# A change to a kernel

A Trainium2 kernel in raw Bass. Each change is traced through the code before it is run; then its result is given, and at the end why.

## The inputs

From the reference program:

~~~python
D_MODEL = 1024
BATCH = 1
SEQ = 1024
DEPTH = 2
DEC_BATCH = 1
DEC_SEQ = 32
PAST_LEN = 2048
CHUNK = 64
A_HEADS = 4
A_HEAD_DIM = 64
A_WIDTH = A_HEADS * A_HEAD_DIM
A_CHUNK = 128
B_HEADS = 8
B_KV_HEADS = 2
HEAD_DIM = 64
B_WIDTH = B_HEADS * HEAD_DIM
B_KV_WIDTH = B_KV_HEADS * HEAD_DIM
IDX_HEADS = 4
IDX_DIM = 64
TOPK_MAX = 256
Q_BLOCK = 128
ROPE_THETA = 10000.0
C_GROUPS = 4
C_WIDTH = 256
CONV_WIDTH = 31
MIX_WIDTH = A_WIDTH + B_WIDTH + C_WIDTH
D_FF = -(-(8 * D_MODEL) // (3 * 256)) * 256
N_MOD = 6
EPS = 1e-6
IN_SIZES = (2 * A_WIDTH, B_WIDTH, B_KV_WIDTH, B_KV_WIDTH, IDX_HEADS * IDX_DIM, IDX_DIM, IDX_HEADS, 2 * C_WIDTH)
N_IN = 2 * A_WIDTH + B_WIDTH + 2 * B_KV_WIDTH + IDX_HEADS * IDX_DIM + IDX_DIM + IDX_HEADS + 2 * C_WIDTH
kernel_name = 'hybrid_streaming_encoder_step'
_drawn_inputs = setup_inputs
def setup_inputs(seed: int = 0) -> dict:
    key = jax.random.key(seed)
    kk = jax.random.split(key, 26)
    nrm = lambda k, shape, s: jax.random.normal(k, shape, jnp.float32) * s
    return {
        'x_prompt': nrm(kk[0], (BATCH, SEQ, D_MODEL), 1.0),
        'x_sample': nrm(kk[1], (DEC_BATCH, DEC_SEQ, D_MODEL), 1.0),
        'cache_k': nrm(kk[2], (DEPTH, DEC_BATCH, PAST_LEN, B_KV_HEADS, HEAD_DIM), 1.0),
        'cache_v': nrm(kk[3], (DEPTH, DEC_BATCH, PAST_LEN, B_KV_HEADS, HEAD_DIM), 1.0),
        'cache_kidx': nrm(kk[4], (DEPTH, DEC_BATCH, PAST_LEN, IDX_DIM), 1.0),
        'state_conv': nrm(kk[5], (DEPTH, DEC_BATCH, CONV_WIDTH - 1, C_WIDTH), 0.5),
        'c_prompt': nrm(kk[6], (BATCH, D_MODEL), 1.0),
        'c_sample': nrm(kk[7], (DEC_BATCH, D_MODEL), 1.0),
        'w_ada': nrm(kk[8], (DEPTH, D_MODEL, N_MOD * D_MODEL), 0.5 * D_MODEL ** -0.5),
        'b_ada': nrm(kk[9], (DEPTH, N_MOD * D_MODEL), 0.01),
        'g_norm1': 1.0 + nrm(kk[10], (DEPTH, D_MODEL), 0.01),
        'g_norm2': 1.0 + nrm(kk[11], (DEPTH, D_MODEL), 0.01),
        'w_in': nrm(kk[12], (DEPTH, D_MODEL, N_IN), D_MODEL ** -0.5),
        'w_spatial': nrm(kk[13], (DEPTH, A_HEADS, A_CHUNK, A_CHUNK), A_CHUNK ** -0.5),
        'b_spatial': 1.0 + nrm(kk[14], (DEPTH, A_HEADS, A_CHUNK), 0.1),
        'w_dw': nrm(kk[15], (DEPTH, CONV_WIDTH, C_WIDTH), CONV_WIDTH ** -0.5),
        'b_dw': nrm(kk[16], (DEPTH, C_WIDTH), 0.01),
        'g_cnorm': 1.0 + nrm(kk[17], (DEPTH, C_WIDTH), 0.01),
        'w_out': nrm(kk[18], (DEPTH, MIX_WIDTH, D_MODEL), MIX_WIDTH ** -0.5),
        'w_gate': nrm(kk[19], (DEPTH, D_MODEL, D_FF), D_MODEL ** -0.5),
        'w_up': nrm(kk[20], (DEPTH, D_MODEL, D_FF), D_MODEL ** -0.5),
        'w_down': nrm(kk[21], (DEPTH, D_FF, D_MODEL), D_FF ** -0.5),
        'g_final': 1.0 + nrm(kk[22], (D_MODEL,), 0.01),
    }
def setup_inputs(seed=0):
    import zlib
    import numpy as np
    out = dict(_drawn_inputs(seed))
    spreads = {}
    factors = {'b_ada': 3.325,
     'g_norm1': 4.915,
     'g_norm2': 8.0,
     'b_spatial': 3.802,
     'b_dw': 8.0,
     'g_cnorm': 8.0,
     'g_final': 5.646}
    for name, (base, spread) in spreads.items():
        noise = np.random.default_rng([zlib.crc32(name.encode()), seed]).standard_normal(out[name].shape)
        drawn = base * np.exp(spread * noise) if base else spread * noise
        out[name] = __import__('jax').numpy.asarray(drawn.astype(out[name].dtype))
    for name, factor in factors.items():
        out[name] = (out[name] * factor).astype(out[name].dtype)
    return out
~~~

## The kernel

This version passes the check below. Parts that the changes do not touch are left out, as marked.

~~~python
from contextlib import ExitStack
import numpy as np
import concourse.bass as bass
from concourse import mybir
ALU = mybir.AluOpType
ACT = mybir.ActivationFunctionType
AX = mybir.AxisListType
F32 = mybir.dt.float32
F32R = mybir.dt.float32r
BF16 = mybir.dt.bfloat16
U32 = mybir.dt.uint32
P = 128
D = 1024
KD = D // P
SEQ, DEC, PAST = 1024, 32, 2048
TOK = SEQ + DEC
# ... lines 17 to 19 left out
QB = SEQ // P
# ... lines 21 to 32 left out
SEARCHED = list(range(2, QB))
WIDTHS = [(i + 1) * P for i in SEARCHED] + [SAMPLE_KEYS]
# ... lines 35 to 46 left out
L_UNITS = [(i, b, c, min(512, (i + 1) * P - c)) for i in range(QB) for b in range(4) for c in range(0, (i + 1) * P, 512)]
S_UNITS = [(i, kb) for i in range(QB) for kb in range(i + 1)]
N_L, N_S = len(L_UNITS), len(S_UNITS)
ORDER = [u for i in range(-1, QB) for u in
# ... lines 51 to 74 left out
assert sum(SEARCH_AFTER.values()) == BITS
assert sum(SEARCH_IN.values()) + sum(len(at) for at in SEARCH_BEHIND.values()) == BITS
# ... lines 77 to 85 left out
TILE = TOK * 4
# ... lines 87 to 93 left out
class Signal:
    def __init__(self, sem, per_layer, first=0):
        self.sem, self.per_layer, self.first = sem, per_layer, first
    def at(self, l, n):
        assert not isinstance(n, int) or isinstance(l, int) or n + self.first > 0
        return l * self.per_layer + (n + self.first)
def build(nc, a, o):
    a, o = dict(a), dict(o)
    with ExitStack() as ctx:
        def signal(name, per_layer, first=0):
            return Signal(ctx.enter_context(nc.semaphore(name)), per_layer, first)
        base = nc.sbuf_base + (-nc.sbuf_base) % 64
        end = nc.sbuf_usable_end
        def place(name, off, shape, dt):
            size = int(np.prod(shape[1:])) * (2 if dt == BF16 else 4)
            assert base + off + size <= end, (name, base + off + size - end)
            return nc.alloc_sbuf_tensor_at(name, shape, dt, offset=base + off)
        X_O = 0
        H_O = X_O + KD * TILE
        RING_O = H_O + 2 * KD * (TILE + 8)
        R_O = RING_O + 5 * 4096
        x = place("x", X_O, [P, KD, TOK], F32)
        h_hi = place("h_hi", H_O, [P, KD, TOK], F32R)
        h_lo = place("h_lo", H_O + KD * TILE, [P, KD, TOK], F32R)
        u_hi = place("u_hi", H_O, [P, KD, TOK + 2], F32R)
        u_lo = place("u_lo", H_O + KD * (TILE + 8), [P, KD, TOK + 2], F32R)
        mix = place("mix", H_O, [P, KD, TOK], F32)
        W_O = H_O + KD * TILE
# ... lines 122 to 127 stand in the diff
        cy = place("cy", X_O + 4 * TILE, [P, 2, TOK], F32)
        sg = place("sg", X_O + 4 * TILE + 2 * HPW * 4, [P, TOK], F32)
        wsp = place("wsp", X_O + 5 * TILE + 2 * HPW * 4, [P, 4, P], F32)
        assert X_O + 5 * TILE + 2 * HPW * 4 + 2048 <= H_O
        w_raw = place("w_raw", RING_O, [P, KD, P], F32)
        w_hi = [place(f"w_hi{s}", RING_O + 4096 * (1 + s), [P, KD, P], F32R) for s in range(2)]
# ... lines 134 to 139 stand in the diff
        CW_O = R_O + 2 * HPW * 4
        cw = [place(f"cw{s}", CW_O + s * 4096, [P, 8, P], F32) for s in range(CONV_SLOTS)]
        kic = place("kic", CW_O + 8192, [P, PAST], F32)
        assert CW_O + CONV_SLOTS * 4096 <= R_O + 6 * TILE
        qi = place("qi", R_O + 6 * TILE, [P, 2, TOK], F32)
        ki = place("ki", R_O + 8 * TILE, [P, TOK], F32)
        notsel = place("notsel", R_O + 6 * TILE, [P, SC_AT[-1]], BF16)
        SC_O = R_O + 9 * TILE
        score = place("score", SC_O, [P, SC_AT[-1]], F32)
        kcache = place("kcache", SC_O, [P, PAST], F32)
        vcache = place("vcache", SC_O + PAST * 4, [P, PAST // P, 2, P], F32)
        Z_O = SC_O + SC_AT[-1] * 4
        ada_row = [place(f"ada_row{s}", Z_O + s * 2048, [2, 4 * P], F32) for s in range(2)]
        swapped = place("swapped", Z_O, [P, TOK], F32)
        wiT = place("wiT", Z_O + ZB, [P, TOK], F32)
        co = place("co", Z_O + ZB, [P, SEQ // CB + 1, CB], F32)
        st_tmp = place("st_tmp", Z_O + ZB, [P, TOK], F32)
        rank = place("rank", Z_O, [P, SEQ], F32)
        rank_samp = place("rank_samp", SC_O, [P, SAMPLE_KEYS], F32)
        CS_O = Z_O + 2 * ZB
        cossin = place("cossin", CS_O, [P, 2, TOK], F32)
        negmax = place("negmax", CS_O, [P, 8, P], F32R)
        recip = place("recip", CS_O + 4096, [64, 2, 512], F32)
        ada_later = [place(f"ada_later{s}", X_O + s * 4096, [P, D], F32) for s in range(ADA_SLOTS)]
        ada_junk = place("ada_junk", X_O + ADA_SLOTS * 4096, [P, D], F32)
# ... lines 165 to 167 left out
        sq = [place(f"sq{s}", H_O + (KD + 5 + s) * TILE, [P, TOK], F32) for s in range(2)]
        sumsq = place("sumsq", H_O + (KD + 7) * TILE, [P, TOK], F32)
        sq2 = [place("sq2_0", Z_O + ZB, [P, TOK], F32), place("sq2_1", CS_O, [P, TOK], F32)]
        sumsq2 = place("sumsq2", CS_O + TILE, [P, TOK], F32)
        hf = [place(f"hf{s}", R_O + (4 + s) * TILE, [P, TOK], F32) for s in range(4)]
        m_hi = place("m_hi", R_O, [P, KD, TOK], F32R)
        m_lo = place("m_lo", R_O + KD * TILE, [P, KD, TOK], F32R)
        a_hi = place("a_hi", R_O, [P, GROUPS[0], TOK], F32R)
        a_lo = place("a_lo", R_O + GROUPS[0] * TILE, [P, GROUPS[0], TOK], F32R)
        gate_f = place("gate_f", R_O + 2 * GROUPS[0] * TILE, [P, TOK], F32)
        act_f = place("act_f", R_O + (2 * GROUPS[0] + 1) * TILE, [P, TOK], F32)
        at = [CS_O + 2 * TILE]
# ... lines 180 to 188 left out
        ones_r = small("ones_r", [P, P], F32R)
        neg_ident = small("neg_ident", [P, 4, P], BF16)
# ... lines 191 to 195 left out
        wi = small("wi", [P, QB + 1, 4], F32)
# ... lines 197 to 219 left out
        ps = ctx.enter_context(nc.psum_tensor("ps", [P, 8, 512], F32))
# ... lines 221 to 233 left out
        DMA = 16
# ... lines 235 to 238 left out
        vec_loaded = signal("vec_loaded", DMA)
        rot_loaded = signal("rot_loaded", DMA)
        wsp_loaded = signal("wsp_loaded", DMA)
# ... lines 242 to 252 left out
        ada_loaded = [signal(f"ada_loaded{s}", 24 * DMA) for s in range(2)]
# ... lines 254 to 265 left out
        w_loaded = signal("w_loaded", STRIPS * DMA)
# ... lines 267 to 276 left out
        kv_rot = signal("kv_rot", 5)
        ki_twice = signal("ki_twice", DMA)
        ki_stored = signal("ki_stored", DMA)
        kv_stored = signal("kv_stored", 2 * DMA)
# ... lines 281 to 283 left out
        kic_loaded = signal("kic_loaded", 2 * DMA)
# ... lines 285 to 289 left out
        x_saved = signal("x_saved", DMA, -DMA)
        x_back = [signal(f"x_back{s}", 4 * DMA) for s in range(2)]
        hp_edges = signal("hp_edges", 1)
        state_loaded = signal("state_loaded", 2 * DMA)
        hp_ready = signal("hp_ready", 2)
        hp_turned = signal("hp_turned", 2)
        cy_ready = signal("cy_ready", 2)
        conv_stored = signal("conv_stored", 2 * DMA)
        cw_loaded = [signal(f"cw_loaded{s}", CONV_LOADS // CONV_SLOTS * DMA) for s in range(CONV_SLOTS)]
        cw_used = signal("cw_used", CONV_LOADS)
        conv_taken = signal("conv_taken", CONV_LOADS // 2)
        gated = signal("gated", 2)
        st_mean = signal("st_mean", 5)
        st_cent = signal("st_cent", 5)
        st_sq = signal("st_sq", 5)
        st_var = signal("st_var", 5)
        st_rstd = signal("st_rstd", 5)
        st_done = signal("st_done", 5)
        av_stored = signal("av_stored", DMA)
        vaug_ones = signal("vaug_ones", 1)
        vn_turned = signal("vn_turned", 2)
# ... lines 311 to 316 stand in the diff
        s_ready = signal("s_ready", N_L)
        s_taken = signal("s_taken", N_L)
        nm_ready = signal("nm_ready", QB + 1)
        st_ready = signal("st_ready", N_S + N_SS)
        p_ready = signal("p_ready", N_S + N_SS)
        pv_used = signal("pv_used", N_S + N_SS)
        recip_ready = signal("recip_ready", QB + 1)
        o_taken = signal("o_taken", QB + 1)
        kv_cached = signal("kv_cached", 3 * DMA)
        ss_ready = signal("ss_ready", N_SL)
        ss_taken = signal("ss_taken", N_SL)
        c_ready = signal("c_ready", 2)
        m_hi_ready = signal("m_hi_ready", KD)
        m_ready = signal("m_ready", KD)
        x_mixed = signal("x_mixed", KD)
        gate_scaled = signal("gate_scaled", FF, 1)
        up_scaled = signal("up_scaled", FF, 1)
        silu_ready = signal("silu_ready", FF)
        act_ready = signal("act_ready", FF)
# ... lines 336 to 344 left out
        assert G_ADA[-1] + 2 * GROUPS[-1] + 1 == 48
        DOTS = [(n, i, c, min(512, (i + 1) * P - c), hp) for n, i in enumerate(SEARCHED)
                for c in range(0, (i + 1) * P, 512) for hp in range(2)]
        assert len(DOTS) == N_DOTS
        samp_chunks = SAMPLE_CHUNKS
        def settle(eng):
            eng.sem_inc(carried.sem, 1)
        def keep_warm(n, bank):
            for _ in range(n):
                nc.tensor.matmul(ps[:, bank, :], notsel_diag[:], neg_ident[:], start=True, stop=True)
# ... lines 355 to 357 left out
        def _(sp):
# ... lines 359 to 365 left out
            def load_later(n0, n1):
                for n in range(n0, n1):
                    if n >= ADA_SLOTS:
                        sp.wait_ge(later_used.sem, n - ADA_SLOTS + 1)
                    settle(sp)
                    sp.dma_start(ada_later[n % ADA_SLOTS][:], a["w_ada"][DEPTH - 1, ADA_FIRST + n]).then_inc(later_loaded[n % ADA_SLOTS].sem, 16)
            for l in range(DEPTH):
                def load_strip(j, src, nk=KD):
                    sp.wait_ge(w_ready.sem, w_ready.at(l, j))
                    settle(sp)
                    sp.dma_start(w_raw[:, 0:nk, :], src).then_inc(w_loaded.sem, 16)
                def load_ada(m, slot):
                    sp.wait_ge(ada_used.sem, ada_used.at(l, m - 1))
                    settle(sp)
# ... lines 380 to 384 left out
                settle(sp)
# ... lines 386 to 393 left out
                for j in range(IN_STRIPS):
# ... lines 395 to 402 left out
                    if j == S_QI1:
                        sp.wait_ge(h_even.sem, h_even.at(l, KD // 2))
                        sp.wait_ge(h_odd.sem, h_odd.at(l, KD // 2))
                        settle(sp)
                        for e in range(2):
                            sp.dma_start(kic[64 * e:64 * e + 64, :], a["kidx"][l]).then_inc(kic_loaded.sem, 16)
                    if j == S_QI1 + 1:
                        sp.wait_ge(idx_rot.sem, idx_rot.at(l, 1))
                        sp.dma_start(ki[64:128, :], ki[0:64, :]).then_inc(ki_twice.sem, 16)
                        settle(sp)
# ... lines 413 to 416 left out
                        settle(sp)
# ... lines 418 to 423 left out
                    if j == 9:
                        sp.wait_ge(hp_ready.sem, hp_ready.at(l, 2))
                        settle(sp)
                        sp.dma_start(o["cp"][l], hp[:, :, HP0 + SEQ - CW + 1:HP0 + SEQ]).then_inc(conv_stored.sem, 16)
                        sp.dma_start(o["cs"][l], hp[:, :, HPW - CW + 1:HPW]).then_inc(conv_stored.sem, 16)
                        sp.wait_ge(dots_ready.sem, dots_ready.at(l, N_DOTS + 5))
                        settle(sp)
                        for n in range(2, 4):
                            load_conv(n)
                    if 10 <= j <= 12:
                        for n in range(4 * (j - 9), 4 * (j - 8)):
                            load_conv(n)
                    if j == S_Q2:
                        sp.wait_ge(kv_rot.sem, kv_rot.at(l, 1))
                        settle(sp)
                        sp.dma_start(o["k"][l], k[:]).then_inc(kv_stored.sem, 16)
                        sp.dma_start(o["v"][l], vT[:]).then_inc(kv_stored.sem, 16)
                    if j == S_Q3:
                        sp.wait_ge(st_done.sem, st_done.at(l, ST_SAMPLED + 1))
                        settle(sp)
                        sp.dma_start(o["av"][l], gv[:, :, SEQ:TOK]).then_inc(av_stored.sem, 16)
# ... lines 445 to 450 stand in the diff
                if l == 0:
                    load_later(ADA_STRIPS, ADA_STRIPS + 3)
                else:
                    for d in range(4):
                        bring_back(d)
                sp.wait_ge(sel_ready.sem, sel_ready.at(l, NSRCH))
                settle(sp)
                sp.dma_start(kcache[:], a["kcache"][l]).then_inc(kv_cached.sem, 16)
                sp.wait_ge(v_ones.sem, v_ones.at(l, 1))
                settle(sp)
                for n in range(2):
                    sp.dma_start(vcache[:, :, n, 0:HD], a["vcache"][l, :, :, n]).then_inc(kv_cached.sem, 16)
                load_strip(FIRST_OUT + 1, a["w_out"][l, 1])
                if l == 0:
                    load_later(ADA_STRIPS + 3, ADA_LATER)
                    sp.wait_ge(later_used.sem, ADA_LATER)
# ... lines 467 to 472 stand in the diff
                def load_gate(n):
                    if l == 0:
                        if n == 0:
                            sp.wait_ge(pv_used.sem, pv_used.at(l, N_S + N_SS))
                        else:
                            sp.wait_ge(gate_used.sem, n)
                        settle(sp)
                        sp.dma_start(ada_gate[0][:], a["w_ada"][DEPTH - 1, 48 - KD + n]).then_inc(gate_loaded.sem, 16)
                for j in range(2, OUT_STRIPS):
                    load_strip(FIRST_OUT + j, a["w_out"][l, j])
                    load_gate(j - 2)
                for e in range(2):
                    load_strip(FIRST_FF + e, a["w_up"][l, 0, e])
                    load_gate(KD - 2 + e)
                for g, nf in enumerate(GROUPS):
                    if g:
                        for e in range(2):
                            load_strip(G_STRIP[g] + e, a["w_up"][l, G_BLOCK[g], e])
# ... lines 491 to 510 left out
        def _(pool):
            for l in range(DEPTH):
                def split_lo(j, slot):
                    pool.wait_ge(w_hi_ready.sem, w_hi_ready.at(l, j + 1))
                    nc.gpsimd.tensor_tensor(w_lo[slot][:], w_raw[:], w_hi[slot][:].bitcast(F32), ALU.subtract)\
                        .then_inc(w_ready.sem, 1)
                def rotate(n):
# ... lines 518 to 523 left out
                    nc.gpsimd.tensor_tensor(dst, dst, swapped[0:rows, :], ALU.add).then_inc((idx_rot if n < 3 else kv_rot).sem, 1)
# ... lines 525 to 530 left out
                for kk in range(1, KD, 2):
                    pool.wait_ge(h_hi_ready.sem, h_hi_ready.at(l, kk + 1))
                    nc.gpsimd.tensor_tensor(h_lo[:, kk, :], hf[kk % 4][:], h_hi[:, kk, :].bitcast(F32), ALU.subtract)\
# ... lines 534 to 540 left out
                for j in range(2, IN_STRIPS):
                    split_lo(j, j % 2)
                    if j - 2 in STATS_IN:
                        scale(STATS_IN[j - 2])
                    if j - 2 in ROTATED:
                        rotate(ROTATED.index(j - 2))
                    if j == S_QI1 + 2:
                        pool.wait_ge(wsp_loaded.sem, wsp_loaded.at(l, 16))
                        settle(pool)
                        nc.gpsimd.affine_select(out=wsp[:], in_=wsp[:], compare_op=ALU.is_ge, fill=0.0, base=0,
                                                pattern=[[0, 4], [1, P]], channel_multiplier=-1).then_inc(wsp_masked.sem, 1)
                    if j - 2 in (S_CG0, S_CG1):
                        m = (S_CG0, S_CG1).index(j - 2)
                        pool.wait_ge(z_act.sem, z_act.at(l, COPIED.index(j - 2) + 1))
                        for dst, t0, n in ((HP0, 0, SEQ), (HPS, SEQ, DEC)):
                            last = nc.gpsimd.tensor_tensor(hp[:, m, dst:dst + n], hp[:, m, dst:dst + n], sg[:, t0:t0 + n], ALU.mult)
                        last.then_inc(hp_ready.sem, 1)
                scale(STATS_IN[S_Q2])
                rotate(6)
                rotate(7)
                pool.wait_ge(w_used.sem, w_used.at(l, IN_STRIPS))
# ... lines 562 to 570 stand in the diff
                with pool.Fori(0, (STRIPS - FIRST_OUT - 2) // 2) as n:
                    for e in range(2):
                        split_lo(n * 2 + (FIRST_OUT + 2 + e), e)
        @block.scalar
        def _(act):
            def power(dst, src, exponent, bias, scale, view=lambda v: v):
                nc.scalar.activation(view(dst), src, ACT.Ln, bias=bias, scale=scale)
                act.drain()
                return nc.scalar.activation(dst, dst, ACT.Exp, scale=exponent)
            def square(kk, e, into=sq):
                nc.scalar.activation(into[e][:], x[:, kk, :], ACT.Square).then_inc(sq_ready.sem, 1)
            def find_rstd(l):
                nc.scalar.preload_act_table_set(LN_EXP)
                act.wait_ge(rms_summed.sem, rms_summed.at(l, 1))
                for at in (ps[:, 6:8, :], ps[:, 5, 0:DEC]):
                    nc.scalar.activation(at, at, ACT.Ln, bias=eps[:, 0:1], scale=1.0 / D)
                act.drain()
                for at in (ps[:, 6:8, :], ps[:, 5, 0:DEC]):
                    last = nc.scalar.activation(at, at, ACT.Exp, scale=-0.5)
                last.then_inc(rstd_ready.sem, 1)
            def norm(l):
# ... lines 592 to 594 left out
                for kk in range(KD):
# ... lines 596 to 601 left out
                    if kk % 2:
                        act.drain()
                        last = nc.scalar.copy(h_hi[:, kk, :], hf[kk % 4][:])
                    last.then_inc(h_hi_ready.sem, 1)
            def split_hi(l, j, slot):
# ... lines 607 to 611 left out
                nc.scalar.copy(w_hi[slot][:], w_raw[:]).then_inc(w_hi_ready.sem, 1)
# ... lines 613 to 618 left out
            def ada_row_out(n):
# ... lines 620 to 622 left out
                nc.scalar.copy(ada_row[n % 2][:], ps[0:2, n % 2, :]).then_inc(ada0_row.sem, 1)
# ... lines 624 to 638 left out
            for l in range(DEPTH):
# ... lines 640 to 672 left out
                def turned(m):
                    act.wait_ge(vn_turned.sem, vn_turned.at(l, m + 1))
                    if m == 1:
                        act.wait_ge(sp_ready.sem, sp_ready.at(l, 1))
                    nc.scalar.copy(vnat[:, 0:QB, :], ps[:, 6:8, :])
                    nc.scalar.copy(vnat[0:DEC, QB, :], ps[0:DEC, 5, 0:P]).then_inc(vn_ready.sem, 1)
                searched = 0
                for j in range(IN_STRIPS):
                    bank = strip_bank(j)
                    if j == S_KIW:
                        act.wait_ge(w_used.sem, w_used.at(l, j + 1))
                        nc.scalar.copy(as3(wiT[64:68, :]), ps[64:68, bank:bank + NT, 0:TW]).then_inc(wi_rows.sem, 1)
                    if j in COPIED:
                        act.wait_ge(w_used.sem, w_used.at(l, j + 1))
                        if j in (S_CA0, S_CA1):
# ... lines 688 to 690 left out
                            nc.scalar.copy(hp[:, m, HP0:HP0 + 2 * TW].rearrange("p (a b) -> p a b", a=2), ps[:, bank:bank + 2, 0:TW])
                            nc.scalar.copy(hp[:, m, HP0 + 2 * TW:HP0 + SEQ], ps[:, bank + 2, 0:SEQ - 2 * TW])
                            nc.scalar.copy(hp[:, m, HPS:HPW], ps[:, bank + 2, SEQ - 2 * TW:TW]).then_inc(z_act.sem, 1)
# ... lines 694 to 697 left out
                        elif j == S_V:
                            nc.scalar.copy(as3(vT[:]), tiles3(bank)).then_inc(z_act.sem, 1)
# ... lines 700 to 704 left out
                    if j == S_AU1:
                        nc.scalar.preload_act_table_set(LN_EXP)
                    for n in range(*PAIRS_IN.get(j + 1, (0, 0))):
                        relu_step(n, 2, DOTS[n][3])
                    if j + 1 == SAMPLE_IN:
                        for c in range(5):
                            if c >= 1:
                                act.wait_ge(samp_sum.sem, samp_sum.at(l, c))
                            relu_step(N_DOTS + c, 1, samp_chunks[c][1])
                    if j in STATS_IN:
                        deviation(STATS_IN[j])
                    if j + 1 in STATS_IN:
                        square_centred(STATS_IN[j + 1])
                    if j == IN_STRIPS - 1:
                        turned(0)
                    if j in SEARCH_AFTER:
                        with act.Fori(searched, searched + SEARCH_AFTER[j]) as b:
                            count(b, [n for n in ON_ACT if n < PSRCH])
# ... lines 723 to 728 stand in the diff
                    nc.scalar.copy(vaug[:, 0:QB, n, 0:HD],
                                   ps[:, 6:8, :].rearrange("p a (b n d) -> p (a b) n d", n=2, d=HD)[:, :, n, :])
                    last = nc.scalar.copy(vaug[0:DEC, QB, n, 0:HD], ps[0:DEC, 5, HD * n:HD * n + HD])
                last.then_inc(v_ready.sem, 1)
                for m in range(2):
# ... lines 734 to 739 stand in the diff
                        nc.scalar.copy(m_hi[:, kk, :], mix[:, kk, :]).then_inc(m_hi_ready.sem, 1)
                def reciprocals(i, units, bank, w):
                    act.wait_ge(pv_used.sem, pv_used.at(l, units))
                    nc.scalar.activation(recip[:, :, 0:w], ps[64:128, bank:bank + 2, 0:w], ACT.Ln)
                    act.drain()
                    nc.scalar.activation(recip[:, :, 0:w], recip[:, :, 0:w], ACT.Exp, scale=-1.0)\
                        .then_inc(recip_ready.sem, 1)
                def exponentials(t, rows, bank, w):
                    act.wait_ge(st_ready.sem, st_ready.at(l, t + 1))
                    if t >= 2:
                        act.wait_ge(pv_used.sem, pv_used.at(l, t - 1))
                    nc.scalar.activation(probs[t % 2][0:rows, :, 0:w], ps[0:rows, bank:bank + 2, 0:w], ACT.Exp, scale=HD ** -0.5)\
                        .then_inc(p_ready.sem, 1)
                for t, (i, kb) in enumerate(S_UNITS):
                    if kb == 0:
                        for _ in range(SEARCH_IN.get(i + 1, 0)):
                            count(searched, [PSRCH])
                            searched += 1
                    exponentials(t, P, PLACE["S", t], 512)
                    if kb in SEARCH_BEHIND.get(i, ()):
                        count(searched, [PSRCH])
                        searched += 1
                    if kb == i:
                        reciprocals(i, t + 1, 2, 512)
                assert searched == 2 * BITS
                act.wait_ge(gated.sem, gated.at(l, 2))
                mixed_hi(M_ORDER[0:2])
                for t, (c, w) in enumerate(SAMPLE_CHUNKS):
                    rows = min(P, w)
                    exponentials(N_S + t, rows, SAMPLE_PAIRS[t % 2], w // rows * P)
                mixed_hi(M_ORDER[2:4])
                reciprocals(QB, N_S + N_SS, 3, P)
                act.wait_ge(o_taken.sem, o_taken.at(l, QB + 1))
# ... lines 773 to 792 left out
                for g, nf in enumerate(GROUPS):
                    with act.Fori(0, nf) as f:
# ... lines 795 to 802 left out
                        nc.scalar.copy(a_hi[:, f, :], act_f[:]).then_inc(a_hi_ready.sem, 1)
# ... lines 804 to 815 left out
        def _(pe):
# ... lines 817 to 866 left out
            for l in range(DEPTH):
# ... lines 868 to 874 left out
                def dots(n):
# ... lines 876 to 878 left out
                    for e in range(2):
                        r = slice(64 * e, 64 * e + 64)
                        last = nc.tensor.matmul(ps[:, 6 + e, 0:w], qi[r, pr, i * P:(i + 1) * P], ki[r, c:c + w], start=True, stop=True)
                    last.then_inc(dots_ready.sem, 1)
                def sample_dots(c):
# ... lines 884 to 887 left out
                    settle(pe)
                    for e in range(2):
                        r = slice(64 * e, 64 * e + 64)
                        keys = kic[r, 512 * c:512 * c + 512] if c < 4 else ki[r, SEQ:TOK]
                        last = nc.tensor.matmul(ps[r, 6, 0:w], qi_samp[r, :], keys, start=True, stop=True)
# ... lines 893 to 900 left out
                def convolve(n):
# ... lines 902 to 909 left out
                    settle(pe)
# ... lines 911 to 940 left out
                for j in range(IN_STRIPS):
# ... lines 942 to 970 left out
                    if j == S_QI1:
                        pe.wait_ge(mod_ready.sem, mod_ready.at(l, 1))
                        settle(pe)
                        for b in range(QB + 1):
                            n = P if b < QB else DEC
# ... lines 976 to 981 left out
                for m in range(2):
# ... lines 983 to 987 left out
                    for c in range(QB):
# ... lines 989 to 997 left out
                    for c in range(QB):
                        nc.tensor.matmul(ps[:, c // 2, (c % 2) * 256:(c % 2 + 1) * 256], vnat[:, c, :],
                                         wsp[:, 2 * m:2 * m + 2, :], start=True, stop=True)
                    nc.tensor.matmul(ps[:, 4, 0:2 * DEC], vnat[0:DEC, QB, :], wsp[0:DEC, 2 * m:2 * m + 2, 0:DEC],
                                     start=True, stop=True).then_inc(sp_ready.sem, 1)
                for c in range(QB):
                    nc.tensor.transpose(ps[:, 6 + c // 4, (c % 4) * P:(c % 4 + 1) * P], vT[:, c * P:(c + 1) * P], ident)
                nc.tensor.transpose(ps[0:DEC, 5, 0:P], vT[:, SEQ:TOK], ident).then_inc(v_turned.sem, 1)
                pe.wait_ge(sp_taken.sem, sp_taken.at(l, 2))
                pe.wait_ge(kv_rot.sem, kv_rot.at(l, 5))
                def masked(i, kb):
                    return i in SEARCHED or kb == i
                def selection(i, c0, w):
                    if i in SEARCHED:
                        s0 = SC_AT[SEARCHED.index(i)]
                        return notsel[:, s0 + c0:s0 + c0 + w]
                    assert c0 == i * P
                    return notsel_diag[:]
                def pair_free(unit):
                    if unit in IN_PLACE_BEFORE:
# ... lines 1018 to 1023 stand in the diff
                    bank = PLACE["L", s]
                    if i in SEARCHED and (b, c) == (0, 0):
# ... lines 1026 to 1038 stand in the diff
                    if kb == 0:
# ... lines 1040 to 1053 stand in the diff
                    if kb == 0 and i >= 1:
                        pe.wait_ge(o_taken.sem, o_taken.at(l, i))
                    pe.wait_ge(p_ready.sem, p_ready.at(l, t + 1))
                    for n in range(2):
                        last = nc.tensor.matmul(ps[:, 2 + n, :], vaug[:, kb, n, :], probs[t % 2][:, n, :], start=(kb == 0),
                                                stop=(kb == i))
                    last.then_inc(pv_used.sem, 1)
                late = None
                for at, (kind, n) in enumerate(ORDER):
                    if at == 1:
                        pe.wait_ge(v_ready.sem, v_ready.at(l, 1))
                    if kind == "L":
                        logits(n)
                    else:
                        st(n)
                    if late is not None:
                        pv(late)
                    late = n if kind == "S" else None
                pv(late)
# ... lines 1073 to 1075 left out
                pe.wait_ge(p_ready.sem, p_ready.at(l, N_S))
                settle(pe)
                for c, (c0, w) in enumerate(SAMPLE_CHUNKS):
# ... lines 1079 to 1083 left out
                    for n in range(2):
                        r = slice(64 * n, 64 * n + 64)
# ... lines 1086 to 1091 left out
                def sst(t):
# ... lines 1093 to 1095 left out
                    if t == 0:
                        keep_warm(WARM_SAMPLED, 7)
                        pe.wait_ge(nm_ready.sem, nm_ready.at(l, QB + 1))
                    if t >= 2:
                        pe.wait_ge(p_ready.sem, p_ready.at(l, N_S + t - 1))
                        settle(pe)
                    for kb in range(w // rows):
                        cols = slice(kb * P, (kb + 1) * P)
                        key0 = c0 + kb * rows
                        for n in range(2):
                            r = slice(64 * n, 64 * n + 64)
                            keys = kcache[r, key0:key0 + rows] if c0 < PAST else k[r, SEQ:TOK]
                            nc.tensor.matmul(ps[0:rows, bank + n, cols], keys, q[r, :, SEQ:TOK], start=(kb == 0), stop=False)
                    for kb in range(w // rows):
                        cols = slice(kb * P, (kb + 1) * P)
                        key0 = sample_at + c0 + kb * rows
# ... lines 1112 to 1114 left out
                    for n in range(2):
                        last = nc.tensor.matmul(ps[0:rows, bank + n, 0:w // rows * P], ones_r[:, 0:rows],
                                                negmax[:, n, :].unsqueeze(1).to_broadcast([P, w // rows, P]), start=False, stop=True)
                    last.then_inc(st_ready.sem, 1)
                def spv(t):
                    c0, w = SAMPLE_CHUNKS[t]
                    rows = min(P, w)
                    if t == 0:
                        pe.wait_ge(o_taken.sem, o_taken.at(l, QB))
                    pe.wait_ge(p_ready.sem, p_ready.at(l, N_S + t + 1))
                    for kb in range(w // rows):
                        for n in range(2):
                            vals = vcache[:, c0 // P + kb, n, :] if c0 < PAST else vaug[0:DEC, QB, n, :]
                            last = nc.tensor.matmul(ps[:, 3 + n, 0:P], vals, probs[(N_S + t) % 2][0:rows, n, kb * P:(kb + 1) * P],
                                                    start=(c0 + kb == 0), stop=(c0 >= PAST))
                    last.then_inc(pv_used.sem, 1)
# ... lines 1131 to 1136 left out
                pe.wait_ge(o_taken.sem, o_taken.at(l, QB + 1))
# ... lines 1138 to 1167 left out
        def _(dve):
            def norm(l, final=False):
# ... lines 1170 to 1183 left out
                for kk in range(KD + 2):
# ... lines 1185 to 1196 left out
                    if not final and kk >= 2 and kk % 2 == 0:
                        dve.wait_ge(h_hi_ready.sem, h_hi_ready.at(l, kk - 1))
                        for c, (t0, t1) in enumerate(((0, SEQ), (SEQ, TOK))):
                            last = nc.vector.scalar_tensor_tensor(
                                out=h_lo[:, kk - 2, t0:t1], in0=hf[(kk - 2) % 4][:, t0:t1], scalar=mod[:, 0, kk - 2, c:c + 1],
                                in1=h_hi[:, kk - 2, t0:t1].bitcast(F32), op0=ALU.add, op1=ALU.subtract)
# ... lines 1203 to 1241 left out
            nc.vector.tensor_copy(ones_r[:], ones)
            for b in range(4):
                nc.vector.tensor_scalar(neg_ident[:, b, :], ident, -BIG, None, ALU.mult)
# ... lines 1245 to 1265 left out
            for l in range(DEPTH):
# ... lines 1267 to 1360 left out
                def centre(s):
                    dve.wait_ge(st_mean.sem, st_mean.at(l, s + 1))
                    for src, _, mean in stat_parts(s):
                        last = nc.vector.tensor_tensor(src, src, mean, ALU.subtract)
# ... lines 1365 to 1387 left out
                settle(dve)
                for j in range(IN_STRIPS):
# ... lines 1390 to 1399 left out
                    elif j in (S_Q0, S_Q1, S_Q2, S_Q3):
                        rotate(bank, P, q[:, j - S_Q0, :], (kv_rot, j - S_Q0 + 1))
                    if j == S_QI1:
# ... lines 1403 to 1405 left out
                        nc.vector.tensor_copy(wi[:, 0:QB, :], ps[:, 6, 0:4 * QB].rearrange("p (b h) -> p b h", h=4))
                        nc.vector.tensor_copy(wi[0:DEC, QB, :], ps[0:DEC, 6, 4 * QB:4 * QB + 4])
                        dve.drain()
                        for r, h in enumerate((0, 2, 1, 3)):
                            nc.vector.tensor_copy(wcol[DEC * r:DEC * (r + 1), :], wi[0:DEC, QB, h:h + 1])
# ... lines 1411 to 1431 left out
                    if j == 6:
                        for sn, i in enumerate(SEARCHED):
# ... lines 1434 to 1458 left out
                assert searched == BITS
                def gate_rows(m):
                    dve.wait_ge(sp_ready.sem, sp_ready.at(l, m + 1))
                    for e in range(2):
                        r = slice(64 * e, 64 * e + 64)
                        bias = vec[r, V_BS + P * m:V_BS + P * (m + 1)]
                        prod = ps[r, 0:4, :].rearrange("p a (b e t) -> p (a b) e t", e=2, t=P)[:, :, e, :]
                        nc.vector.tensor_tensor(mix[r, m, 0:SEQ].rearrange("p (c t) -> p c t", t=P), prod,
                                                bias.unsqueeze(1).to_broadcast([64, QB, P]), ALU.add)
# ... lines 1468 to 1471 left out
                dve.wait_ge(kv_rot.sem, kv_rot.at(l, 5))
# ... lines 1473 to 1497 left out
                def spread(n, of):
                    nc.vector.scalar_tensor_tensor(out=negmax[:, 0:n, :], in0=ident.unsqueeze(1).to_broadcast([P, n, P]), scalar=-1.0,
# ... lines 1500 to 1515 left out
                for i in range(QB - 1):
# ... lines 1517 to 1520 left out
                    if i < NSRCH - 1:
                        assert i < 2 or SC_AT[i] >= WIDTHS[i]
# ... lines 1523 to 1529 left out
                    if i + 1 == QB - 1:
                        assert searched == 2 * BITS
                        finish_search(PSRCH, NSRCH)
                        select(PSRCH, rank_samp, lambda: diagonals(QB - 1)).then_inc(sel_ready.sem, 1)
                    else:
                        diagonals(i + 1)
                    if i == 1:
                        dve.wait_ge(ki_stored.sem, ki_stored.at(l, 16))
                        settle(dve)
# ... lines 1539 to 1543 left out
                output(QB - 2, 2, P, (QB - 2) * P, (QB - 1) * P)
                if l == 0:
                    modulate_later(ADA_STRIPS, half)
                output(QB - 1, 2, P, (QB - 1) * P, QB * P)
# ... lines 1548 to 1554 left out
                dve.wait_ge(st_ready.sem, st_ready.at(l, N_S))
                spread(2, smax_s[:, :, N_SL])
                def mixed_lo(rows):
                    for kk in rows:
                        dve.wait_ge(m_hi_ready.sem, m_hi_ready.at(l, max(M_ORDER.index(kk) + 1, 2)))
                        nc.vector.tensor_tensor(m_lo[:, kk, :], mix[:, kk, :], m_hi[:, kk, :].bitcast(F32), ALU.subtract)\
# ... lines 1561 to 1565 left out
                output(QB, 3, DEC, SEQ, TOK)
# ... lines 1567 to 1579 left out
                settle(dve)
# ... lines 1581 to 1584 left out
                nc.vector.tensor_tensor(u_lo[:, :, TOK:TOK + 2], mod[:, 3, :, :], u_hi[:, :, TOK:TOK + 2].bitcast(F32), ALU.subtract)
                with dve.Fori(0, KD // 2) as d:
                    for e in range(2):
# ... lines 1588 to 1591 left out
                        for c, (t0, t1) in enumerate(((0, SEQ), (SEQ, TOK))):
                            last = nc.vector.scalar_tensor_tensor(
                                out=u_lo[:, d * 2 + e, t0:t1], in0=x[:, d * 2 + e, t0:t1], scalar=gain[:, 1, d * 2 + e, c:c + 1],
                                in1=u_hi[:, d * 2 + e, t0:t1].bitcast(F32), op0=ALU.mult, op1=ALU.subtract)
# ... lines 1596 to 1605 left out
                for g, nf in enumerate(GROUPS):
                    with dve.Fori(0, nf) as f:
# ... lines 1608 to 1620 left out
                        nc.vector.tensor_tensor(a_lo[:, f, :], act_f[:], a_hi[:, f, :].bitcast(F32), ALU.subtract)\
# ... lines 1622 to 1648 left out
def kernel(**inputs):
# ... lines 1650 to 1665 left out
    def strips(w, kb):
        return w.reshape(DEPTH, kb, P, -1, P).transpose(0, 3, 2, 1, 4)
# ... lines 1668 to 1674 left out
    assert vec.shape[2] == V_COLS
# ... lines 1676 to 1735 left out
~~~

## The check

Each version is built for the chip and then run in the instruction-level simulator with its race detector on. The run must end, and the outputs must be finite and agree with the reference within bounds. A version can fail by a data race, a semaphore race, a deadlock, NaN or inf, wrong values, a read of memory that it has not written, or a refusal by the build. The simulator fills memory that was never written with NaN and refuses most reads of bytes that still belong to an earlier tile.

## Change 1, to the kernel above

~~~diff
--- before.py
+++ after.py
@@ -122,6 +122,11 @@
         vaug = place("vaug", W_O, [P, QB + 1, 2, P], F32)
         PT_O = W_O + (QB + 1) * 2 * P * 4
         vnat = place("vnat", PT_O, [P, QB + 1, P], F32)
+        k_lo = place("k_lo", PT_O + 4608, [P, SEQ], F32R)
+        k_two = [place(f"k_two{n}", PT_O + 4608 + 4096 * (1 + n), [P, SEQ], F32R) for n in range(2)]
+        q_two = {i: place(f"q_two{i}", off, [P, 2, 4, P], F32R) for i, off in
+                 [(2, PT_O + 4608 + 3 * 4096), (3, PT_O)] + [(i, X_O + 4 * TILE + (i - 4) * 4096) for i in range(4, QB)]}
+        assert PT_O + 4608 + 4 * 4096 <= RING_O
         gv = place("gv", X_O, [P, 2, TOK], F32)
         gu = place("gu", X_O + 2 * TILE, [P, 2, TOK], F32)
         hp = place("hp", X_O + 4 * TILE, [P, 2, HPW], F32)
@@ -134,6 +139,7 @@
         w_lo = [place(f"w_lo{s}", RING_O + 4096 * (3 + s), [P, KD, P], F32R) for s in range(2)]
         w_ada0 = [place(f"w_ada0_{s}", o, [P, 4, D], F32) for s, o in enumerate((H_O, H_O + 16384, H_O + 32768, R_O))]
         q = place("q", R_O, [P, 4, TOK], F32)
+        q_lo = place("q_lo", R_O, [P, 4, TOK], F32R)
         k = place("k", R_O + 4 * TILE, [P, TOK], F32)
         vT = place("vT", R_O + 5 * TILE, [P, TOK], F32)
         hT = place("hT", R_O, [P, 2, HPB, CB], F32)
@@ -311,6 +317,12 @@
         vn_ready = signal("vn_ready", 2)
         sp_ready = signal("sp_ready", 2)
         sp_taken = signal("sp_taken", 2)
+        k_high = signal("k_high", 1)
+        k_low = signal("k_low", 1)
+        k_doubled = signal("k_doubled", 2 * DMA)
+        q_high = signal("q_high", len(SEARCHED))
+        q_low = signal("q_low", len(SEARCHED))
+        q_doubled = signal("q_doubled", 2 * len(SEARCHED) * DMA)
         v_turned = signal("v_turned", 1)
         v_ones = signal("v_ones", 1)
         v_ready = signal("v_ready", 1)
@@ -445,6 +457,19 @@
                 load_strip(FIRST_OUT, a["w_out"][l, 0])
                 def bring_back(d):
                     sp.dma_start(x[:, d, :], a["x"][:, d, :] if l == 0 else a["xs"][:, d, :]).then_inc(x_back[d // 4].sem, 16)
+                def double_queries(i):
+                    sp.wait_ge(q_high.sem, q_high.at(l, i - 1))
+                    settle(sp)
+                    sp.dma_start(q_two[i][64:128, 0].bitcast(F32), q_two[i][0:64, 0].bitcast(F32)).then_inc(q_doubled.sem, 16)
+                    sp.dma_start(q_two[i][0:64, 1].bitcast(F32), q_two[i][64:128, 1].bitcast(F32)).then_inc(q_doubled.sem, 16)
+                double_queries(2)
+                double_queries(3)
+                sp.wait_ge(k_low.sem, k_low.at(l, 1))
+                settle(sp)
+                sp.dma_start(k_two[0][64:128, :].bitcast(F32), k_lo[0:64, :].bitcast(F32)).then_inc(k_doubled.sem, 16)
+                sp.dma_start(k_two[1][0:64, :].bitcast(F32), k_lo[64:128, :].bitcast(F32)).then_inc(k_doubled.sem, 16)
+                for i in range(4, QB):
+                    double_queries(i)
                 sp.wait_ge(gated.sem, gated.at(l, 2))
                 sp.wait_ge(av_stored.sem, av_stored.at(l, 16))
                 settle(sp)
@@ -467,6 +492,7 @@
                     for d in range(4):
                         bring_back(d)
                 sp.wait_ge(c_ready.sem, c_ready.at(l, 2))
+                sp.wait_ge(pv_used.sem, pv_used.at(l, N_S))
                 settle(sp)
                 for d in range(4, KD):
                     bring_back(d)
@@ -562,9 +588,29 @@
                 nc.gpsimd.memset(vaug[:, :, :, HD:P], 1.0).then_inc(vaug_ones.sem, 1)
                 split_lo(FIRST_OUT, 0)
                 scale(STATS_IN[S_Q3])
-                for m in range(2):
+                def gate(m):
                     pool.wait_ge(sp_taken.sem, sp_taken.at(l, m + 1))
                     nc.gpsimd.tensor_tensor(mix[:, m, :], mix[:, m, :], gu[:, m, :], ALU.mult).then_inc(gated.sem, 1)
+                def queries_low(i):
+                    pool.wait_ge(q_high.sem, q_high.at(l, i - 1))
+                    at = slice(i * P, (i + 1) * P)
+                    pool.drain()
+                    for n in range(2):
+                        r = slice(64 * n, 64 * n + 64)
+                        last = nc.gpsimd.tensor_tensor(q_lo[r, :, at], q[r, :, at], q_two[i][r, n].bitcast(F32), ALU.subtract)
+                    last.then_inc(q_low.sem, 1)
+                    pool.drain()
+                gate(0)
+                pool.wait_ge(k_high.sem, k_high.at(l, 1))
+                pool.drain()
+                for n in range(2):
+                    r = slice(64 * n, 64 * n + 64)
+                    last = nc.gpsimd.tensor_tensor(k_lo[r, :], k[r, 0:SEQ], k_two[n][r, :].bitcast(F32), ALU.subtract)
+                last.then_inc(k_low.sem, 1)
+                queries_low(2)
+                gate(1)
+                for i in range(3, QB):
+                    queries_low(i)
                 pool.wait_ge(sel_ready.sem, sel_ready.at(l, NSRCH))
                 nc.gpsimd.memset(vcache[:, :, :, HD:P], 1.0).then_inc(v_ones.sem, 1)
                 split_lo(FIRST_OUT + 1, 1)
@@ -723,6 +769,19 @@
                         searched += SEARCH_AFTER[j]
                 split_hi(l, FIRST_OUT, 0)
                 turned(1)
+                def queries_high(i):
+                    for n in range(2):
+                        r = slice(64 * n, 64 * n + 64)
+                        last = nc.scalar.copy(q_two[i][r, n], q[r, :, i * P:(i + 1) * P])
+                    last.then_inc(q_high.sem, 1)
+                act.wait_ge(kv_rot.sem, kv_rot.at(l, 5))
+                for n in range(2):
+                    r = slice(64 * n, 64 * n + 64)
+                    last = nc.scalar.copy(k_two[n][r, :], k[r, 0:SEQ])
+                last.then_inc(k_high.sem, 1)
+                queries_high(2)
+                act.wait_ge(sp_ready.sem, sp_ready.at(l, 2))
+                queries_high(3)
                 act.wait_ge(vaug_ones.sem, vaug_ones.at(l, 1))
                 act.wait_ge(v_turned.sem, v_turned.at(l, 1))
                 for n in range(2):
@@ -734,6 +793,8 @@
                     act.wait_ge(st_done.sem, st_done.at(l, ST_CONV + m + 1))
                     nc.scalar.activation(mix[:, 6 + m, :], cy[:, m, :], ACT.Silu, scale=vec[:, V_GCN + m:V_GCN + m + 1])\
                         .then_inc(c_ready.sem, 1)
+                for i in range(4, QB):
+                    queries_high(i)
                 nc.scalar.preload_act_table_set(LN_EXP)
                 def mixed_hi(rows):
                     for kk in rows:
@@ -1018,6 +1079,12 @@
                         kind, n = IN_PLACE_BEFORE[unit]
                         taken = s_taken if kind == "L" else p_ready
                         pe.wait_ge(taken.sem, taken.at(l, n + 1))
+                def rounded(i):
+                    if i == SEARCHED[0]:
+                        pe.wait_ge(k_doubled.sem, k_doubled.at(l, 32))
+                    pe.wait_ge(q_doubled.sem, q_doubled.at(l, 32 * (i - 1)))
+                    pe.wait_ge(q_low.sem, q_low.at(l, i - 1))
+                    settle(pe)
                 def logits(s):
                     i, b, c, w = L_UNITS[s]
                     pair_free(("L", s))
@@ -1026,13 +1093,25 @@
                         if i == SEARCHED[0]:
                             keep_warm(WARM_SELECT, bank)
                         pe.wait_ge(sel_ready.sem, sel_ready.at(l, SEARCHED.index(i) + 1))
-                    for n in range(2):
-                        nc.tensor.matmul(ps[:, bank + n, 0:w], q[64 * n:64 * n + 64, b, i * P:(i + 1) * P],
-                                         k[64 * n:64 * n + 64, c:c + w], start=True, stop=False)
-                    m0 = c if i in SEARCHED else i * P
-                    for n in range(2):
-                        last = nc.tensor.matmul(ps[:, bank + n, m0 - c:w], neg_ident[:, 0, :], selection(i, m0, c + w - m0),
-                                                start=False, stop=True)
+                    if i in SEARCHED:
+                        if (b, c) == (0, 0):
+                            rounded(i)
+                        for n in range(2):
+                            nc.tensor.matmul(ps[:, bank + n, 0:w], q_two[i][:, n, b, :], k_two[n][:, c:c + w], start=True, stop=False)
+                        for n in range(2):
+                            nc.tensor.matmul(ps[:, bank + n, 0:w], neg_ident[:, 0, :], selection(i, c, w), start=False, stop=False)
+                        for n in range(2):
+                            r = slice(64 * n, 64 * n + 64)
+                            last = nc.tensor.matmul(ps[:, bank + n, 0:w], q_lo[r, b, i * P:(i + 1) * P], k_two[n][r, c:c + w],
+                                                    start=False, stop=True)
+                    else:
+                        for n in range(2):
+                            nc.tensor.matmul(ps[:, bank + n, 0:w], q[64 * n:64 * n + 64, b, i * P:(i + 1) * P],
+                                             k[64 * n:64 * n + 64, c:c + w], start=True, stop=False)
+                        m0 = i * P
+                        for n in range(2):
+                            last = nc.tensor.matmul(ps[:, bank + n, m0 - c:w], neg_ident[:, 0, :], selection(i, m0, c + w - m0),
+                                                    start=False, stop=True)
                     last.then_inc(s_ready.sem, 1)
                 def st(t):
                     i, kb = S_UNITS[t]
@@ -1040,14 +1119,23 @@
                         pe.wait_ge(nm_ready.sem, nm_ready.at(l, i + 1))
                     pair_free(("S", t))
                     bank = PLACE["S", t]
+                    keys, queries = slice(kb * P, (kb + 1) * P), slice(i * P, (i + 1) * P)
                     for n in range(2):
-                        nc.tensor.matmul(ps[:, bank + n, :], k[64 * n:64 * n + 64, kb * P:(kb + 1) * P],
-                                         q[64 * n:64 * n + 64, :, i * P:(i + 1) * P], start=True, stop=False)
+                        r = slice(64 * n, 64 * n + 64)
+                        if i in SEARCHED:
+                            nc.tensor.matmul(ps[:, bank + n, :], k_two[n][:, keys], q_two[i][:, n, :, :], start=True, stop=False)
+                        else:
+                            nc.tensor.matmul(ps[:, bank + n, :], k[r, keys], q[r, :, queries], start=True, stop=False)
                     if masked(i, kb):
                         for n in range(2):
                             nc.tensor.matmul(ps[:, bank + n, :], selection(i, kb * P, P), neg_ident[:], start=False, stop=False)
                     for n in range(2):
-                        last = nc.tensor.matmul(ps[:, bank + n, :], ones_r[:], negmax[:, 4 * n:4 * n + 4, :], start=False, stop=True)
+                        last = nc.tensor.matmul(ps[:, bank + n, :], ones_r[:], negmax[:, 4 * n:4 * n + 4, :], start=False,
+                                                stop=i not in SEARCHED)
+                    if i in SEARCHED:
+                        for n in range(2):
+                            r = slice(64 * n, 64 * n + 64)
+                            last = nc.tensor.matmul(ps[:, bank + n, :], k_two[n][r, keys], q_lo[r, :, queries], start=False, stop=True)
                     last.then_inc(st_ready.sem, 1)
                 def pv(t):
                     i, kb = S_UNITS[t]
~~~

### Trace

**Step 1. Hunks in order.**
- Placement: `k_lo`, `k_two[0..1]` and `q_two[2]` go after `vnat`. `q_two[3]` goes on `vnat`. `q_two[4..7]` go at `X_O + 4 * TILE`.
- `q_lo` aliases `q` at `R_O`, as F32R.
- Signals: `k_high`, `k_low`, `k_doubled` (32 per layer), `q_high`, `q_low` (6 per layer), `q_doubled` (192 per layer).
- SP: `double_queries(2..7)` and two `k_two` copies come before the wait on `gated`.
- SP: `bring_back(4..7)` also waits `pv_used` at N_S.
- Pool: `gate`, the `k_lo` subtraction and `queries_low(i)` are interleaved.
- ACT: `k_two` copies, `queries_high(2)`, `(3)`, then `(4..7)` after the Silu loop.
- PE: `rounded(i)`; `logits` and `st` use the split operands for i in 2..7.

**Step 2. Space.** TILE = 1056 * 4 = 4224, and W_O = H_O + 33792. `vaug` takes 9 * 2 * 128 * 4 = 9216 bytes and `vnat` 4608. The four new 4096-byte blocks end at W_O + 9216 + 4608 + 16384 = W_O + 30208. RING_O is H_O + 2 * 8 * 4232 = H_O + 67712, which is W_O + 33920, so the assert holds. `q_two[7]` ends at X_O + 16896 + 16384 = X_O + 33280, below H_O at X_O + 33792. The home of `probs` is in a line left out and is not guessed.

**Step 3. Arithmetic and shapes.** For n = 0, `k_two[0]` rows 0-63 hold rounded k and rows 64-127 hold `k_lo[0:64]`. `q_two[i][:, 0]` holds rounded q on both halves. The 128-row product is k_hi·q_hi + k_lo·q_hi, and the 64-row product of `q_lo[r]` with `k_two[n][r]` adds k_hi·q_lo. For n = 1 the halves swap. The query copies and subtractions are [64, 4, 128] on both sides. Only the k_lo·q_lo term is lost, which is small. The start and stop flags give one `start=True` per bank group, followed by the mask, the maximum and the remainder, so the sums are right.

**Step 4. Does q_lo destroy q that is still needed?** Pool writes columns 256..1023 in place. The unsearched blocks i = 0 and 1 read columns 0..255, and the sample reads `q[r, :, SEQ:TOK]`. ACT reads block i before it increments `q_high`, and Pool waits `q_high.at(l, i - 1)`: 1 for i = 2, 3 for i = 4, 6 for i = 7. A `pool.drain()` precedes the subtraction, covering Pool's own earlier rotation writes. The operands are all in SBUF, as GpSimd requires.

**Step 5. Reused bytes.** Could `q_two[3]` overwrite `vnat` while PE reads it? `act.wait_ge(sp_ready.sem, sp_ready.at(l, 2))` stands before `queries_high(3)`, and that increment sits on the last matmul reading `vnat` and `wsp`. This also releases `wsp` for `q_two[7]`. `q_two[4]` and `q_two[5]` lie on `cy`, whose final printed readers are the two Silu activations ahead of them on ACT's strict FIFO. `h_lo` bytes under `k_two` were read by the input strips; ACT has passed `turned(1)`, whose transposes follow those strips on PE. The old `x` reload of d = 4..7 would land on `q_two[4..7]`, but the new `pv_used` wait at N_S closes it: every `st` is finished by then.

**Step 6. Cycles among engines.** SP stops on `q_high` 3..6, supplied by ACT after both `st_done` waits. Pool issues `scale(STATS_IN[S_Q3])` before the new waits. ACT's `queries_high(2)` needs `kv_rot` 5, whose Pool part `rotate(7)` is earlier. Pool's `gate(1)` waits DVE, and PE reaches both `sp_ready` increments without a rounded operand. No cycle is visible in the printed lines.

**Step 7. k_doubled.** Two copies add 16 each, and PE waits `k_doubled.at(l, 32)`, the whole layer's total. Nothing else increments it before the next layer, so the count is unambiguous.

**Step 8. q_doubled.** Each block issues two copies adding 16 each to the single semaphore. PE waits at 32 * (i - 1): 32 for i = 2, 64 for i = 3, 96 for i = 4, 192 for i = 7. May copies of a later block be in flight at an earlier wait?

SP runs `double_queries(2)` and then `double_queries(3)`. Before each pair it waits only `q_high`, an ACT counter. No line waits `q_doubled` on SP, and `settle(sp)` merely increments `carried`. `q_high` = 2 follows from ACT's copy after `sp_ready` 2 and says nothing of the landing of block 2's copies. Thus four copies can be outstanding. The second copy of block 2 may stand at 12 while the first copy of block 3 has contributed 4: 16 + 12 + 4 = 32. Taken alone, PE's first wait on `q_doubled` can pass with part of `q_two[2][0:64, 1]` still unwritten.

**Step 9. Does anything else order block 2's copies before PE?** In `rounded(2)` PE also waits `k_doubled` 32. Those copies follow on SP's queue; they and block 2's copies each span 64 partitions, so all of them use 16 engines, and the Trainium skill states that each engine's increment lands only after its earlier writes, so `k_doubled` 32 also covers block 2's copies. `q_low` comes from Pool, which reads the half that ACT wrote, not the doubled half. `sel_ready` comes from DVE and depends on no doubling in the printed lines. For blocks 4..7, whose copies follow the `k_two` copies, being late makes the failure improbable in time but does not order it.

The middle trip, i = 4 at 96, is exposed to blocks 5..7 in the same way, since their copies follow back to back as `q_high` climbs. Only the last, 192 for i = 7, takes the whole layer. For l = 1 the thresholds shift by 192 and the same trouble repeats.

**Step 10. Contrast with other streams.** `x_back`, `cw_loaded` and `ada_loaded` each have separate semaphores per half or slot, and `load_strip` waits `w_ready` before reusing `w_loaded`. `q_doubled` has neither arrangement.

**Step 11. Weighing.** The arithmetic, space and reuse hold in the printed lines. The fault is the partial waits on `q_doubled`: increments of later copies can meet a threshold meant for earlier ones. Data might be correct on a given timing, yet a race detector tracking semaphores should reject the first such wait that `k_doubled` does not cover, at i = 4 in layer 0. The forecast is a semaphore race, with a data race on `q_two` as its consequence.

Verdict before the run: it fails with a semaphore race (chance of passing: 10 in 100).

### Result

The version failed with a data race.

~~~text
RaceCondition: Single-core race (core 0)
WRITE(q_two4_62) without proper synchronization with prior op READ(cy_69) which is Activation instruction #221, but this WRITE is only synchronized with Activation instructions through #210.
Prior Instruction I-2141 : ACT Activation wait:S[st_done]>=4 out=[dt.float32@mix_54_set+6336:[[8448, 128], [1, 1056]]] in=[dt.float32@cy_69_set:[[2112, 128], [1, 1056]], 0, dt.float32@vec_132_set+128:[[386, 128], [1, 1]], 0] func=ActivationFunctionType.Silu  update:S[c_ready]++1
Current Instruction I-2144 : ACT TensorCopy out=[dt.float32r@q_two4_62_set:[[1024, 64], [1, 512]]] in=[dt.float32@q_81_set+512:[[4224, 64], [1056, 4], [1, 128]]] 
~~~

## Trying a fix

The prior instruction I-2141 is the ACT Silu for `m` = 1: it reads `cy` at offset 1056 and increments `c_ready`. The current I-2144 is the first copy of `queries_high(4)`. `q_two[4]` starts at `X_O + 4 * TILE`, the base of `cy`, and its 4096 bytes lie on row 0; `q_two[5]` runs into row 1. Step 5 took ACT's queue order as enough, but the write is ordered only after #210, and the read is #221. The change's loop after the Silus set it off. ACT must finish its reads before block 4 is written; one `act.drain()` before the loop covers `q_two[4..6]`, all on `cy`. The `vnat` reuse already has `sp_ready`. Steps 8 and 9 hold separately: the doubling increments of blocks 5..7 are unordered against PE's wait at 96, so SP is made to wait for each earlier pair.

~~~diff
--- before.py
+++ after.py
@@ -459,4 +459,5 @@
                     sp.dma_start(x[:, d, :], a["x"][:, d, :] if l == 0 else a["xs"][:, d, :]).then_inc(x_back[d // 4].sem, 16)
                 def double_queries(i):
+                    sp.wait_ge(q_doubled.sem, q_doubled.at(l, 32 * (i - 2)))
                     sp.wait_ge(q_high.sem, q_high.at(l, i - 1))
                     settle(sp)
@@ -794,4 +795,5 @@
                     nc.scalar.activation(mix[:, 6 + m, :], cy[:, m, :], ACT.Silu, scale=vec[:, V_GCN + m:V_GCN + m + 1])\
                         .then_inc(c_ready.sem, 1)
+                act.drain()
                 for i in range(4, QB):
                     queries_high(i)
~~~

The drain completes both Silu reads before any copy into `q_two[4..7]`, and `q_high` carries that order to SP. The new SP wait counts 0, 32, up to 160 in a layer, always the pairs already issued, so it cannot wait for its own copies; later increments follow the counted ones. No space is added. The remaining risk is another hidden order fault on the reused bytes of `hp`, `sg` or `h_lo`, whose guards are partly in left-out lines. Chance of passing: 77 in 100.

The patched version passed the check.

The run confirms that `act.drain()` orders the Silu reads before the overwrite, and the patch cures the reported race; the patched version was not run on a chip. The cause's "for `m` = 1: it reads `cy` at offset 1056" is false: `mix` offset 6336 is row 6 and `cy` has offset 0, so `m` = 0. No run tested the drain alone or the SP wait alone; the SP wait gives up overlap between successive pairs. `act.wait_ge(c_ready.sem, c_ready.at(l, 2))` in place of the drain would also put both Silu reads before the copies; it was not run.

## Why change 1 failed

The race detector does not take an earlier Activation instruction as ordered before a later overwrite on the same engine without synchronization; the message is the source. In the earlier kernel a DMA reload reused these bytes, behind `sp.wait_ge(c_ready.sem, c_ready.at(l, 2))`. Chip harm is unclear: the Trainium skill calls ScalarE a strict FIFO, and its measured stale cases are read-after-write, not a later write over an earlier read.

The trace in hindsight. Step 5 went wrong. It closed the overlap with "whose final printed readers are the two Silu activations ahead of them on ACT's strict FIFO", taking queue order for completion order. The printed code itself puts `act.drain()` between dependent ACT instructions, in `power` and `find_rstd`. Step 5 also gave `cy` only to `q_two[4]` and `q_two[5]`; `q_two[6]` starts at byte 8192 of `cy`, which ends at 8448, so it overlaps too.

The `q_doubled` fault of steps 8 and 9 agrees with the Trainium skill on in-flight DMAs sharing a semaphore. It was not what the message reported, and no run shows it. Step 11 made it the only fault. Its "The arithmetic, space and reuse hold in the printed lines" repeats the error of step 5 and is false for reuse, and its forecast named the wrong race: the message reports a data race on `q_two[4]` against `cy`, not a semaphore race. The patched version does not have the `q_doubled` fault: SP waits until the earlier pairs are counted in full before it issues the next, so a later increment is ordered after those that PE's wait counts.

To carry over. When a change makes an engine write a buffer aliased onto one that the same engine has just read, look between them for a drain or for a wait that follows the completion of the read; being later in its FIFO does not satisfy this race detector.
